# A change to a kernel

A Trainium2 kernel in raw Bass. Each change is traced through the code before it is run; then its result is given, and at the end why.

## The inputs

From the reference program:

~~~python
D_MODEL = 1024
BATCH = 1
SEQ = 256
DEPTH = 2
CHUNK = 64
N_MIXERS = 2
N_SB_LAYERS = (DEPTH + 1) // 2
N_RG_LAYERS = DEPTH // 2
SB_HEADS = 16
SB_HEAD_DIM = D_MODEL // SB_HEADS
Q_BLOCK = 128
RG_WIDTH = D_MODEL
RG_BLOCKS = 16
RG_BLOCK_DIM = RG_WIDTH // RG_BLOCKS
RG_CONV = 4
RG_C = 8.0
D_FF = 4 * D_MODEL
EPS = 1e-6
DEPTH_2 = 1
N_META = 16
CONV_CH = 512
CONV_KERNEL = 31
RWKV_WIDTH = 512
RWKV_HEAD = 64
RWKV_HEADS = RWKV_WIDTH // RWKV_HEAD
RANK_W = 64
RANK_A = 64
RANK_G = 128
N_BRANCH = 2
SHIFT_TOTAL = 3 * RWKV_WIDTH + RANK_W + RANK_A + RANK_G
IN_SPLITS = [CONV_CH, 2 * CONV_CH, 2 * CONV_CH + SHIFT_TOTAL]
IN_TOTAL = 2 * CONV_CH + SHIFT_TOTAL + N_BRANCH * D_MODEL
RWKV_SPLITS = [RWKV_WIDTH, 2 * RWKV_WIDTH, 3 * RWKV_WIDTH, 3 * RWKV_WIDTH + RANK_W, 3 * RWKV_WIDTH + RANK_W + RANK_A]
PEER_HEADS = 8
PEER_NKEYS = 128
PEER_EXPERTS = PEER_NKEYS * PEER_NKEYS
PEER_DHALF = 128
PEER_TOPK = 16
TOK_BLOCK = 256
RMS_EPS = 1e-6
LN_EPS = 1e-5
GN_EPS = 64e-5
def setup_inputs(seed=0):
    out = dict(first_inputs(seed))
    for name, value in second_inputs(seed + 1).items():
        if name != "x":
            out[name + "_2"] = value
    return out
def setup_inputs(seed=0):
    import zlib
    import numpy as np
    out = dict(_drawn_inputs(seed))
    spreads = {}
    factors = {'rg_conv_b': 2.675,
     'rg_b_a': 53.542,
     'rg_b_x': 25.585,
     'g_mix_2': 3.629,
     'conv_b_2': 28.884,
     'conv_ln_g_2': 40.568,
     'conv_ln_b_2': 43.136,
     'w_up_2': 6.665,
     'k_k_2': 18.789,
     'k_a_2': 3.194,
     'gn_g_2': 49.368,
     'gn_b_2': 47.184,
     'g_ffn_2': 25.792,
     'g_final_2': 31.603}
    for name, (base, spread) in spreads.items():
        noise = np.random.default_rng([zlib.crc32(name.encode()), seed]).standard_normal(out[name].shape)
        drawn = base * np.exp(spread * noise) if base else spread * noise
        out[name] = __import__('jax').numpy.asarray(drawn.astype(out[name].dtype))
    for name, factor in factors.items():
        out[name] = (out[name] * factor).astype(out[name].dtype)
    return out
~~~

## The kernel

This version passes the check below. Parts that the changes do not touch are left out, as marked.

~~~python
import math
import concourse.bass as bass
from concourse import mybir
from contextlib import ExitStack
F32 = mybir.dt.float32
F32R = mybir.dt.float32r
U32 = mybir.dt.uint32
ALU = mybir.AluOpType
ACT = mybir.ActivationFunctionType
AX = mybir.AxisListType
P = 128
D = 1024
KT = D // P
SEQ = 256
META = 16
# ... lines 16 to 18 left out
HD = 64
# ... lines 20 to 23 left out
RH = RW // HD
CH = 64
# ... lines 26 to 29 left out
PH = 8
NK = 128
TOPK = 16
SEL = PH * TOPK
EPS, LN_EPS, GN_EPS = 1e-6, 1e-5, 64e-5
DECAY = -math.exp(-0.5)
LEVELS = 6
# ... lines 37 to 44 stand in the diff
N_ROW_DMAS = 27
class Plan:
    def __init__(self):
        self.n, self.at, self.uses = 0, {}, [0] * BANKS
    def add(self, name, bank=None):
        b = self.n % BANKS if bank is None else bank
        self.n += 1
        self.at[name] = (self.n, b, self.uses[b])
        self.uses[b] += 1
    def loop(self, name, rounds, banks, more=0):
        self.at[name] = (self.n, list(banks), [self.uses[b] for b in banks])
# ... lines 56 to 58 left out
def make_plan():
    plan = Plan()
# ... lines 61 to 69 left out
        for tt in range(2):
# ... lines 71 to 108 left out
    for tt in range(3):
        for s in range(3):
            plan.add(f"nat{s}_{tt}")
    for tt in range(3):
# ... lines 113 to 116 left out
        for tt in range(3):
            plan.add(f"Y{lv}_{tt}")
        for tt in range(3):
# ... lines 120 to 122 left out
    for tt in range(3):
# ... lines 124 to 152 left out
    for m in range(5):
        for j in range(4 * m, min(4 * m + 4, 2 * PH)):
            plan.add(f"pq{j}")
        if m:
            plan.add(f"sc0_{m - 1}")
    by_act = [plan.at[f"pq{j}"][1] for j in range(2 * PH - 4, 2 * PH)]
    for tt in range(2):
        for j, name in enumerate(("xn", "hn")):
            for m in range(2):
                plan.add(f"{name}{tt}_{m}", by_act[2 * j + m])
# ... lines 163 to 168 stand in the diff
                      ("up1", 16), ("down1", 16), ("w_rwkv", 7), ("w_conv", 4), ("w_gate", 8),
                      ("rwkv_out", 2), ("conv_out", 2), ("wo2", 4), ("keys", 1), ("w_q", 8)):
    SLOTS[_name] = _at
    _at += _count
# ... lines 173 to 176 left out
UNITS_OF = []
# ... lines 178 to 208 left out
    for n, (s, _, _) in enumerate(UNITS_OF):
        rel[s] = (True, n + 1)
    return rel
def build(nc, x, norm_mix, norm_mlp, mlp_w1, mlp_w2, sb_w_qkv, sb_w_o, rg_w_in, rg_conv_w,
# ... lines 213 to 217 left out
    with ctx:
        def sb(name, shape, dt=F32):
            return ctx.enter_context(nc.sbuf_tensor(name, shape, dt))
        def sem(name):
            return ctx.enter_context(nc.semaphore(name))
        plan = make_plan()
        release = make_release(plan)
        used_at = make_used_at(plan)
        bank = [ctx.enter_context(nc.psum_tensor(f"bank{b}", [P, 512], F32)) for b in range(BANKS)]
# ... lines 227 to 234 left out
        ident = sb("ident", [P, P])
# ... lines 236 to 255 left out
        def overlay(*tensors):
            made, at = [], 0
            with ExitStack() as stack:
                for t in tensors:
                    if isinstance(t, int):
                        stack.enter_context(nc.sbuf_tensor(f"gap{at}_{t}", [P, t - at], F32))
                        at = t
                        continue
                    name, *shape = t
                    made.append([stack.enter_context(nc.sbuf_tensor(f"{name}_{part}", [P, *shape], F32R))
# ... lines 266 to 268 left out
        (w_a, m_hl), _ = overlay(("w_a", UNITS, KT * P), 10240, ("m", KT, SEQ))
        (u_hl,), SPLIT_END = overlay(2 * UNITS * KT * P, ("u", FF // P, SEQ))
        (y_hl, w_d, w_c), _ = overlay(("y", 2 * RT, SEQ), SPLIT_D, ("w_d", UNITS, KT * P), SPLIT_C,
                                      ("w_c", UNITS, KT * P))
        ARENA = 27942
        arena = sb("arena", [P, ARENA])
        def area(at, *shape):
            size = math.prod(shape)
            assert at + size <= ARENA, (at, shape)
            flat = arena[:, at:at + size]
            if len(shape) == 1:
                return flat
            if len(shape) == 2:
                return flat.rearrange("p (a b) -> p a b", b=shape[1])
            return flat.rearrange("p (a b c) -> p a b c", b=shape[1], c=shape[2])
# ... lines 284 to 303 left out
        Nm, NT, X, XT, Y, MT = (area(10296 + 1536 * j, 3, RH, CH) for j in range(6))
# ... lines 305 to 309 left out
        mix, mt2, ct = area(17464, KT, SEQ), area(19512, SEQ), area(19768, RT, SEQ)
        osq, orr = area(25894, RT, SEQ), area(26918, RT, SEQ)
        keyT, pq = area(0, 2 * PH, NK), area(2048, 2 * PH, SEQ)
        hnat, fnat = area(6840, 2, D), area(8888, 2, D)
# ... lines 314 to 338 stand in the diff
            if j < 12:
                return g_arena[:, j - 8, :]
            t = (sq if j < 14 else xT)[:].rearrange("p k n -> p (k n)")
            return t[:, (j % 2) * D:(j % 2 + 1) * D]
        consts_built, pool_chain, act_chain, dve_chain = map(sem, (
            "consts_built", "pool_chain", "act_chain", "dve_chain"))
        x_loaded, rows_loaded, bd_loaded, updown_loaded, gfin_loaded = map(sem, (
            "x_loaded", "rows_loaded", "bd_loaded", "updown_loaded", "gfin_loaded"))
        w_loaded = [sem(f"w_loaded{j}") for j in range(RING)]
        group_done = sem("group_done")
        bank_free = [sem(f"bank_free{b}") for b in range(BANKS)]
        x_ready, sq_ready, mean_ready, rs_ready, h_ready = map(sem, (
            "x_ready", "sq_ready", "mean_ready", "rs_ready", "h_ready"))
        lnz_ready, sp_ready, cum_done, w_ready, o_done, u_step = map(sem, (
            "lnz_ready", "sp_ready", "cum_done", "w_ready", "o_done", "u_step"))
        h_whole, h_high, w_high, w_split, gate_high, y_high, y_split, mix_high = map(sem, (
            "h_whole", "h_high", "w_high", "w_split", "gate_high", "y_high", "y_split", "mix_high"))
        mix_split = sem("mix_split")
        lam_ready, xc_ready, ri_ready, at_ready, m_ready, mroot_ready, y_ready = map(sem, (
            "lam_ready", "xc_ready", "ri_ready", "at_ready", "m_ready", "mroot_ready", "y_ready"))
        zf_ready, kks_ready, lw_ready, kkn_ready, ksq_ready, lp_ready, p_ready, rk_ready, kb_ready = map(sem, (
            "zf_ready", "kks_ready", "lw_ready", "kkn_ready", "ksq_ready", "lp_ready", "p_ready",
            "rk_ready", "kb_ready"))
        mt_ready, yc_ready, st_ready, owk_ready, osq_ready = map(sem, (
            "mt_ready", "yc_ready", "st_ready", "owk_ready", "osq_ready"))
        cy_ready, csq_ready, cin_ready, cin_sig, yb_in, mix_ready = map(sem, (
            "cy_ready", "csq_ready", "cin_ready", "cin_sig", "yb_in", "mix_ready"))
# ... lines 366 to 374 stand in the diff
            return slice(0, TOK) if j == 5 else slice(META, TOK)
        real = slice(META, TOK)
        block = ctx.enter_context(nc.Block())
        def wait_group(eng, name):
            n, b, _ = plan.at[name]
            eng.wait_ge(group_done, n)
            return bank[b]
        def free(name):
            return bank_free[plan.at[name][1]]
        def wait_out(eng, *names):
            for name in names:
                _, b, used = plan.at[name]
                eng.wait_ge(bank_free[b], used + 1)
        def raw_unit(n):
            s, half, kind = UNITS_OF[n]
            w = wring[:, s % RING, :].rearrange("p (k n) -> p k n", n=512 if kind == "wide" else 256)
            if kind == "rows":
                return w[:, 4 * half:4 * half + 4, :]
# ... lines 393 to 398 left out
        def _(sp_):
            def load(s, src, kt, cols):
                if s >= RING:
                    is_split, n = release[s - RING]
                    sp_.wait_ge(w_split if is_split else group_done, n)
                dst = wring[:, s % RING, 0:kt * cols].rearrange("p (k n) -> p k n", n=cols)
                sp_.dma_start(dst, src).then_inc(w_loaded[s % RING], 16)
# ... lines 406 to 431 left out
            for j in range(8):
                c0 = (D if j < 4 else 0) + 256 * (j % 4)
# ... lines 434 to 451 left out
        def _(pool):
            chain = [0]
            def link(ins):
                chain[0] += 1
                ins.then_inc(pool_chain, 1)
                pool.wait_ge(pool_chain, chain[0])
# ... lines 458 to 490 left out
            hs = head_sum[:].rearrange("p (b j) -> p b j", j=HD)
# ... lines 492 to 526 left out
            g.iota(io16[:], [[1, TOPK]], base=0, channel_multiplier=0,
# ... lines 528 to 533 left out
            for s_, w in ((0, rg_w_a), (1, rg_w_x)):
                wv = w[0].rearrange("(k two) i j -> two i k j", two=2)
                for half in range(2):
                    pool.dma_start(bd[half * HD:(half + 1) * HD, s_, :, half * HD:(half + 1) * HD],
                                   wv[half]).then_inc(bd_loaded, 16)
# ... lines 539 to 567 stand in the diff
            a = nc.scalar
            def link(ins):
                chain[0] += 1
                ins.then_inc(act_chain, 1)
                act.wait_ge(act_chain, chain[0])
            def row(t, at, v, r):
                act.dma_start(rows[at:at + r, t, :], v.rearrange("(r p) -> r p", p=P)).then_inc(rows_loaded, 16)
            for v, src in enumerate((norm_mix[0], norm_mix[1], norm_mlp[0], norm_mlp[1], norm_final)):
                row(0, v * KT, src, KT)
            for v in range(CONV):
                row(0, (5 + v) * KT, rg_conv_w[0, v], KT)
            for v, src in enumerate((rg_conv_b[0], rg_b_a[0], rg_b_x[0], rg_lambda[0], g_mix[0], g_ffn[0])):
                row(0, (9 + v) * KT, src, KT)
            act.dma_start(rows[0:CK * RT, 1, :],
                          conv_w[0].rearrange("t (r p) -> (t r) p", p=P)).then_inc(rows_loaded, 16)
            for v, src in enumerate((conv_b[0], conv_ln_g[0], conv_ln_b[0], w0[0], a0[0], k_k[0], k_a[0],
# ... lines 584 to 587 left out
            def split_high(count=1):
                for n in range(split[0], split[0] + count):
                    s = UNITS_OF[n][0]
                    act.wait_ge(w_loaded[s % RING], 16 * (s // RING + 1))
                    if n >= UNITS and n not in (range(UNIT["w_gate"], UNIT["w_gate"] + UNITS)):
                        act.wait_ge(group_done, used_at[n - UNITS])
                    a.activation(unit(n, 0), raw_unit(n), ACT.Copy).then_inc(w_high, 1)
                split[0] += count
            def split_mlp(layer):
                n0 = UNIT[f"up{layer}"]
                with act.Fori(0, MLP_UNITS // 8 - 1, 1) as i:
                    for n in range(n0 + UNITS, n0 + UNITS + 8):
                        s = UNITS_OF[n][0]
                        act.wait_ge(w_loaded[s % RING], i * 16 + 16 * (s // RING + 1))
                        act.wait_ge(group_done, i * 8 + used_at[n - UNITS])
# ... lines 603 to 726 left out
            for tt in range(3):
                n = CH if tt == 0 else P
                for s_ in range(3):
                    pb = wait_group(act, f"nat{s_}_{tt}")
                    a.activation(nat[s_][0:n, tt, :], pb[0:n, :], ACT.Copy,
                                 scale=-1.0 if s_ == 2 else 1.0).then_inc(free(f"nat{s_}_{tt}"), 1)
# ... lines 733 to 742 left out
            for c in range(NCH):
                p0 = CH * ((c - 1) % 2) if c else 0
                if c:
                    pb = wait_group(act, f"OA_{c}")
                    a.activation(owk[:, :, (c - 1) * CH:c * CH],
                                      pb[:, 0:RT * CH].rearrange("p (q t) -> p q t", t=CH), ACT.Copy).then_inc(free(f"OA_{c}"), 1)
                pb = wait_group(act, f"U_{c}")
                a.activation(Uc[p0:p0 + CH].rearrange("p h v -> p (h v)"), pb[p0:p0 + CH, :], ACT.Copy).then_inc(free(f"U_{c}"), 1)
# ... lines 751 to 761 left out
            a.activation(y_hl[0][:, 0:RT, :], owk, ACT.Copy).then_inc(y_high, 1)
# ... lines 763 to 768 left out
            a.activation(y_hl[0][:, RT:2 * RT, :], cy, ACT.Copy).then_inc(y_high, 1)
            gates(KT + KT // 2, KT // 2)
            split_high(UNITS)
            for m in range(KT):
                if m % 2:
                    split_high()
                act.wait_ge(mix_ready, m + 1)
                a.activation(h_hl[0][:, m, real], mix[:, m, :], ACT.Copy).then_inc(mix_high, 1)
            norm(6, whole=2, units=True)
            def finish(tt):
                act.wait_ge(y_ready2, 2 * tt + 1)
                a.activation(junk, yacc, ACT.Square, accum_out=fsq[:, 0:1]).then_inc(fsum_ready, 1)
                act.wait_ge(y_ready2, 2 * tt + 2)
                a.activation(fsq[:, 2:3], fsq[:, 1:2], ACT.Sqrt).then_inc(fsum_ready, 1)
            for m in range(2 * PH):
                pb = wait_group(act, f"pq{m}")
                if m < 2 * PH - UNITS:
                    split_high()
                a.activation(pq[:, m, :], pb[:, 0:SEQ], ACT.Copy).then_inc(free(f"pq{m}"), 1)
            for tt in range(2):
                for dst, nm in ((fnat, "xn"), (hnat, "hn")):
                    for m in range(2):
# ... lines 791 to 812 stand in the diff
            chain = [0]
            v = nc.vector
            def link(ins):
                chain[0] += 1
                ins.then_inc(dve_chain, 1)
                dve.wait_ge(dve_chain, chain[0])
            def mark(ins):
                chain[0] += 1
                ins.then_inc(dve_chain, 1)
            def settle():
                dve.wait_ge(dve_chain, chain[0])
# ... lines 824 to 827 left out
            def norm(j, gain=None, dst=hT):
# ... lines 829 to 838 left out
                for kt in range(KT):
                    ins = v.scalar_tensor_tensor(dst[:, kt, c], xT[:, kt, c], pc(gain, kt), rs[:, 0:n],
                                                 ALU.mult, ALU.mult)
                    ins.then_inc(h_whole if dst is hT else x_ready, 1)
# ... lines 843 to 1161 left out
            def split_branch(i):
                part = slice(RT * i, RT * (i + 1))
                dve.wait_ge(y_high, i + 1)
                v.tensor_tensor(y_hl[1][:, part, :], (owk, cy)[i], y_hl[0][:, part, :].bitcast(F32),
                                ALU.subtract).then_inc(y_split, 1)
# ... lines 1167 to 1192 left out
            for m in range(KT):
                dve.wait_ge(mix_high, m + 1)
                v.tensor_tensor(h_hl[1][:, m, real], mix[:, m, :], h_hl[0][:, m, real].bitcast(F32),
                                ALU.subtract).then_inc(mix_split, 1)
            residual([f"wo2{m}" for m in range(KT)])
            norm(6, 14)
            for m in range(4):
# ... lines 1200 to 1206 stand in the diff
                for r_ in range(src.shape[1]):
# ... lines 1208 to 1334 stand in the diff
            def open_bank(name):
                _, b, used = plan.at[name]
                if used:
                    pe.wait_ge(bank_free[b], used)
                return bank[b]
            def transposed(dst, src, n):
                return nc.tensor.transpose(dst, src, ident[0:n, 0:n])
            pe.wait_ge(consts_built, 1)
            pe.wait_ge(x_loaded, 32)
            for kt in range(KT):
                pb = open_bank(f"xT{kt}")
                cols = slice(kt * P, (kt + 1) * P)
                transposed(pb[:, 0:META], metanat[0:META, cols], META)
                for tt in range(2):
                    last = transposed(pb[:, META + tt * P:META + (tt + 1) * P], xnat[:, tt, cols], P)
                last.then_inc(group_done, 1)
# ... lines 1351 to 1354 left out
            transposed(pb[:, 256:256 + 10 * RT + ZT], rows[0:10 * RT + ZT, 2, :],
                       10 * RT + ZT).then_inc(group_done, 1)
            def norm(j):
                c = norm_cols(j)
                pb = open_bank(f"ms{j}")
                for kt in range(KT):
                    pe.wait_ge(sq_ready, KT * j + kt + 1)
                    last = mm(pb[:, 0:c.stop - c.start], mean_d[:], sq[:, kt, c], start=kt == 0, stop=kt == KT - 1)
                last.then_inc(group_done, 1)
# ... lines 1364 to 1373 left out
            def project(names, phase, moving, ready=None, first=0):
                for g_, name in enumerate(names):
# ... lines 1376 to 1380 left out
                    for kt in range(kts):
# ... lines 1382 to 1384 left out
                        last = products(pb[:, 0:r[0].shape[-1]],
# ... lines 1386 to 1399 left out
            for j in range(4):
                banks = [open_bank(f"v{j}_{tt}") for tt in range(2)]
                for half in range(2):
                    w = split_unit(UNIT["qkv"] + 2 * KT + 2 * j + half)
                    for tt in range(2):
                        for k in range(4):
                            kt = 4 * half + k
                            last = products(banks[tt][:, 0:256],
# ... lines 1408 to 1552 left out
            for c in range(NCH):
# ... lines 1554 to 1557 left out
                if c:
# ... lines 1559 to 1566 left out
                    for h in range(RH):
                        h_ = slice(HD * (h % 2), HD * (h % 2 + 1))
                        last = mm(pb[h_, CH * (h // 2):CH * (h // 2 + 1)], old[h_, h // 2, :], head(rZ, h, c),
# ... lines 1570 to 1574 left out
                for h in range(RH):
                    hc = slice(HD * h, HD * (h + 1))
                    mm(block(ps, h), nat[1][r_, tt, hc], nat[0][r_, tt, hc], start=h < 2, stop=False,
                       skip_group_check=True)
                pb = open_bank(f"U_{c}")
                pe.wait_ge(yc_ready, c + 1)
                for h in range(RH):
                    last = mm(pb[r_, CH * h:CH * (h + 1)], XT[r_, tt, h, :], Yc[r_, h, :], start=True, stop=True)
# ... lines 1583 to 1589 left out
                for h in range(RH):
                    last = mm(block(ps, h), nat[2][r_, tt, HD * h:HD * (h + 1)], Uc[r_, h, :],
                              start=False, stop=h >= RH - 2, skip_group_check=True)
                last.then_inc(group_done, 1)
                if c:
                    for h in range(RH):
                        last = mm(block(po, h), Uc[r_, h, :], G3[r_, tt - 1, h, :], start=False,
# ... lines 1597 to 1604 left out
            for name, src, ready in (("lm", cy, cy_ready), ("lv", ct, csq_ready)):
                pe.wait_ge(ready, 1)
                pb = open_bank(name)
                for m in range(RT):
                    last = mm(pb[:, 0:SEQ], mean_c[:], src[:, m, :], start=m == 0, stop=m == RT - 1)
                last.then_inc(group_done, 1)
                first = 0 if name == "lm" else KT
# ... lines 1612 to 1619 left out
            for m in range(4):
                pb = open_bank(f"key{m}")
                for j in range(4):
                    last = transposed(pb[:, j * P:(j + 1) * P], w[:, 4 * m + j, :], P)
                last.then_inc(group_done, 1)
            wait_out(pe, *[f"key{m}" for m in range(4)])
            def scores(tt, m):
                pb = open_bank(f"sc{tt}_{m}")
                wait_out(pe, *[f"pq{j}" for j in range(4 * m, 4 * m + 4)])
                for j in range(4):
                    last = mm(pb[:, j * P:(j + 1) * P], pq[:, 4 * m + j, tt * P:(tt + 1) * P],
                              keyT[:, 4 * m + j, :], start=True, stop=True)
                last.then_inc(group_done, 1)
            for m in range(5):
                if m < 4:
                    project([f"pq{j}" for j in range(4 * m, 4 * m + 4)], "w_q", h_real,
                            ready=h_wait(6) if m == 0 else None, first=4 * m)
                if m:
                    scores(0, m - 1)
            for tt in range(2):
                for name, src in (("xn", hT), ("hn", xT)):
                    for m in range(2):
                        pb = open_bank(f"{name}{tt}_{m}")
                        for j in range(4):
                            last = transposed(pb[:, j * P:(j + 1) * P],
                                              src[:, 4 * m + j, META + tt * P:META + (tt + 1) * P], P)
                        last.then_inc(group_done, 1)
# ... lines 1647 to 1666 stand in the diff
        'w_conv_out_2', 'mu_shift_2', 'w0_2', 'w_up_2', 'a0_2', 'a_up_2', 'g_up_2', 'k_k_2', 'k_a_2',
        'r_k_2', 'gn_g_2', 'gn_b_2', 'w_rwkv_out_2', 'w_o_2', 'g_ffn_2', 'w_q_2', 'sub_keys_2',
        'expert_u_2', 'expert_v_2', 'g_final_2']
def kernel(**inputs):
# ... lines 1671 to 1676 left out
    for name in _INS:
        a = _np.ascontiguousarray(inputs[name])
        arrays[f"in_{name}_dram"] = a
        args.append(nc.dram_tensor(f"in_{name}_dram", a.shape, _mybir.dt.from_np(a.dtype), kind="ExternalInput").ap())
    shape = (1, SEQ, D)
    args.append(nc.dram_tensor("out_0_dram", shape, _mybir.dt.float32, kind="ExternalOutput").ap())
# ... lines 1683 to 1685 left out
~~~

## The check

Each version is built for the chip and then run in the instruction-level simulator with its race detector on. The run must end, and the outputs must be finite and agree with the reference within bounds. A version can fail by a data race, a semaphore race, a deadlock, NaN or inf, wrong values, a read of memory that it has not written, or a refusal by the build. The simulator fills memory that was never written with NaN and refuses most reads of bytes that still belong to an earlier tile.

## Change 1, to the kernel above

~~~diff
--- before.py
+++ after.py
@@ -37,8 +37,10 @@
 RING = 4
 SLOT = 2048
 BANKS = 8
-PE_ROWS = (0, 3, 6, 8, 11, 14)
 GR = 16
+BLOCKS = 8
+BSEL = 32
+PE_SLOTS = tuple(range(1, GR, 2))
 UNITS = 4
 MLP_UNITS = 2 * 2 * FF // 256
 NEG = -3.0e38
@@ -163,6 +165,11 @@
     for m, b in enumerate(b for b in range(BANKS) if b not in by_act):
         plan.add(f"sc1_{m}", b)
     return plan
+def gather_row(b, which, r):
+    g = (2 * b + which) * BSEL + r
+    return g % GR, g // GR
+def pe_row(b, r):
+    return (b * BSEL + r) * len(PE_SLOTS) // GR
 SLOTS = {}
 _at = 0
 for _name, _count in (("qkv", 12), ("wo", 4), ("up0", 16), ("down0", 16), ("rg_in", 8), ("rg_o", 4),
@@ -314,25 +321,22 @@
         g_arena = area(10936, 4, D)
         sc, sc2 = area(15032, 2 * PH, NK), area(17080, 2 * PH, NK)
         cand, cand2 = area(19128, PH, TOPK * TOPK), area(21176, PH, TOPK * TOPK)
+        gfin = area(0, D)
         oh = cand2.rearrange("p h n -> p (h n)").rearrange("p (s k) -> p s k", k=TOPK)
         topv, topf = area(23224, 2 * PH, TOPK), area(23480, 2 * PH, TOPK)
         bv, rowf, colf, i1f, i2f = (area(23736 + 128 * j, PH, TOPK) for j in range(5))
         psm = area(24376, PH)
         gsel, dots, coef = (area(24388 + 256 * j, 2, SEL) for j in range(3))
-        dot16 = area(25156, GR)
-        coef16 = area(25172, GR)
         fsq = area(25188, 4)
         junk = area(25192, D)
         yacc = area(26216, D)
-        gfin = area(17080, D)
-        diag = area(2048, len(PE_ROWS), P)
+        diag = area(2048, len(PE_SLOTS), P)
         y_banks = [[bank[plan.at[f"{name}1_{m}"][1]] for m in range(2)] for name in ("xn", "hn")]
         io16 = sb("io16", [P, TOPK])
         topi = sb("topi", [P, 2 * PH, TOPK], U32)
         bi = sb("bi", [P, PH, TOPK], U32)
         bt, bt2 = sb("bt", [P, PH, TOPK], U32), sb("bt2", [P, PH, TOPK], U32)
         eidx = sb("eidx", [P, 2, SEL], U32)
-        eix = [sb(f"eix{h}", [P, GR], U32) for h in range(2)]
         def grow(j):
             if j < 8:
                 return wring[:, j // 2, (j % 2) * D:(j % 2 + 1) * D]
@@ -366,9 +370,9 @@
         io_ready, eidx_ready, gsel_ready, gsel_exp = map(sem, (
             "io_ready", "eidx_ready", "gsel_ready", "gsel_exp"))
         row_loaded = [sem(f"row_loaded{j}") for j in range(GR)]
-        rows_free, eix_copied, slot_seen, dot_saved, coef_copied, dots_ready, gelu_ready = map(sem, (
-            "rows_free", "eix_copied", "slot_seen", "dot_saved", "coef_copied", "dots_ready", "gelu_ready"))
-        diag_ready, pe_used, y_step = map(sem, ("diag_ready", "pe_used", "y_step"))
+        slot_free = [sem(f"slot_free{j}") for j in range(GR)]
+        slot_seen, dots_ready, gelu_ready, coef_ready, diag_ready = map(sem, (
+            "slot_seen", "dots_ready", "gelu_ready", "coef_ready", "diag_ready"))
         y_ready2, fsum_ready, fin_ready, out_written = map(sem, (
             "y_ready2", "fsum_ready", "fin_ready", "out_written"))
         def norm_cols(j):
@@ -539,29 +543,22 @@
             split_low(UNIT["rg_in"] + UNITS + 1, 3 * KT - UNITS - 1)
             split_low_mlp(1)
             split_low(UNIT["w_rwkv"], N_UNITS - UNIT["w_rwkv"])
-            for tt in range(2):
+            pool.wait_ge(group_done, plan.at["hn1_1"][0])
+            for b in range(BLOCKS):
+                tt, m = b // 4, b % 4
+                pool.wait_ge(eidx_ready, b + 1)
+                pool.sem_inc(slot_seen, 1)
                 for which, table in ((0, expert_u), (1, expert_v)):
-                    first = (2 * tt + which) * (SEL // GR)
-                    if which == 0 and tt == 0:
-                        pool.wait_ge(group_done, plan.at["hn1_1"][0])
-                    with pool.Fori(0, SEL // GR // 2, 1) as i:
-                        if which == 0:
-                            pool.wait_ge(eidx_ready, i + (4 * tt + 1))
+                    for r in range(BSEL):
+                        j, before = gather_row(b, which, r)
+                        if before:
+                            pool.wait_ge(slot_free[j], before)
                             pool.sem_inc(slot_seen, 1)
-                        for half in range(2):
-                            r16 = i * (2 * GR) + (first + half) * GR
-                            pool.wait_ge(rows_free, r16 + 1)
-                            pool.sem_inc(slot_seen, 1)
-                            g.tensor_copy(eix[half][:], eidx[:, tt, bass.ds(i * (2 * GR) + half * GR, GR)]
-                                          ).then_inc(eix_copied, 1)
-                            pool.wait_ge(eix_copied, i * 2 + (first + half + 1))
-                            for j in range(GR):
-                                pool.wait_ge(rows_free, r16 + (j + 1))
-                                pool.sem_inc(slot_seen, 1)
-                                g.indirect_dma_start(
-                                    out=grow(j), out_offset=None, in_=table[0],
-                                    in_offset=bass.IndirectOffsetOnAxis(ap=eix[half][:, j:j + 1], axis=0)
-                                ).then_inc(row_loaded[j], 16)
+                        c = BSEL * m + r
+                        g.indirect_dma_start(
+                            out=grow(j), out_offset=None, in_=table[0],
+                            in_offset=bass.IndirectOffsetOnAxis(ap=eidx[:, tt, c:c + 1], axis=0)
+                        ).then_inc(row_loaded[j], 16)
         @block.scalar
         def _(act):
             chain = [0]
@@ -791,22 +788,27 @@
                         pb = wait_group(act, f"{nm}{tt}_{m}")
                         a.activation(dst[:, tt, 512 * m:512 * (m + 1)], pb[:, :], ACT.Copy).then_inc(free(f"{nm}{tt}_{m}"), 1)
             wait_group(act, "sc1_3")
-            for tt in range(2):
-                for m in range(4):
-                    act.wait_ge(gsel_ready, 4 * tt + m + 1)
-                    g3 = gsel[:, tt, 2 * TOPK * m:2 * TOPK * (m + 1)]
-                    a.activation(g3, g3, ACT.Exp).then_inc(gsel_exp, 1)
-                if tt:
-                    act.wait_ge(eidx_ready, 8)
-                    act.dma_start(gfin, g_final.partition_broadcast(P)).then_inc(gfin_loaded, 16)
+            act.dma_start(gfin, g_final.partition_broadcast(P)).then_inc(gfin_loaded, 16)
+            def exponents(b):
+                act.wait_ge(gsel_ready, b + 1)
+                g3 = gsel[:, b // 4, BSEL * (b % 4):BSEL * (b % 4 + 1)]
+                a.activation(g3, g3, ACT.Exp).then_inc(gsel_exp, 1)
+            exponents(0)
+            for b in range(BLOCKS):
+                if b + 1 < BLOCKS:
+                    exponents(b + 1)
+                tt, c0 = b // 4, BSEL * (b % 4)
+                act.wait_ge(dots_ready, b + 1)
+                a.activation(coef[:, tt, c0:c0 + BSEL], dots[:, tt, c0:c0 + BSEL], ACT.Gelu).then_inc(gelu_ready, 1)
+                act.wait_ge(coef_ready, b + 1)
+                for r in range(BSEL):
+                    j, before = gather_row(b, 1, r)
+                    if j in PE_SLOTS:
+                        act.wait_ge(slot_free[j], before)
+                        a.activation(diag[:, pe_row(b, r) % len(PE_SLOTS), :], ident[:], ACT.Copy,
+                                     scale=coef[:, tt, c0 + r:c0 + r + 1]).then_inc(diag_ready, 1)
+                if b == 3:
                     finish(0)
-                act.wait_ge(dots_ready, tt + 1)
-                a.activation(coef[:, tt, :], dots[:, tt, :], ACT.Gelu).then_inc(gelu_ready, 1)
-                with act.Fori(0, SEL // GR, 1) as i:
-                    act.wait_ge(coef_copied, i + (SEL // GR * tt + 1))
-                    for k, j in enumerate(PE_ROWS):
-                        a.activation(diag[:, k, :], ident[:], ACT.Copy,
-                                     scale=coef16[:, j:j + 1]).then_inc(diag_ready, 1)
             finish(1)
         @block.vector
         def _(dve):
@@ -1200,7 +1202,7 @@
                 pb = wait_group(dve, f"key{m}")
                 v.tensor_copy(keyT[:, 4 * m:4 * m + 4, :].rearrange("p a n -> p (a n)"),
                               pb[:, :]).then_inc(free(f"key{m}"), 1)
-            def top16(vals, idx, src, rest):
+            def first8(vals, idx, src, rest):
                 for r_ in range(src.shape[1]):
                     mark(v.max(vals[:, r_, 0:8], src[:, r_, :]))
                 settle()
@@ -1208,127 +1210,132 @@
                     mark(v.max_index(idx[:, r_, 0:8], vals[:, r_, 0:8], src[:, r_, :]))
                     mark(v.match_replace(rest[:, r_, :], vals[:, r_, 0:8], src[:, r_, :], NEG))
                 settle()
-                for r_ in range(src.shape[1]):
+            def second8(vals, idx, rest):
+                for r_ in range(rest.shape[1]):
                     mark(v.max(vals[:, r_, 8:16], rest[:, r_, :]))
                 settle()
-                for r_ in range(src.shape[1]):
+                for r_ in range(rest.shape[1]):
                     mark(v.max_index(idx[:, r_, 8:16], vals[:, r_, 8:16], rest[:, r_, :]))
                 settle()
-            def choose(tt, m):
+            def choose(b, part):
+                tt, m, n = b // 4, b % 4, BSEL
                 hs, hc = slice(2 * m, 2 * m + 2), slice(4 * m, 4 * m + 4)
-                pb = wait_group(dve, f"sc{tt}_{m}")
-                link(v.tensor_copy(sc[:, hc, :].rearrange("p a n -> p (a n)"), pb[:, :]))
-                dve.sem_inc(free(f"sc{tt}_{m}"), 1)
-                top16(topv[:, hc], topi[:, hc], sc[:, hc], sc2[:, hc])
-                mark(v.tensor_copy(topf[:, hc], topi[:, hc]))
-                for h in (2 * m, 2 * m + 1):
-                    mark(v.tensor_tensor(cand[:, h, :].rearrange("p (i j) -> p i j", j=TOPK),
-                                         topv[:, 2 * h, :].unsqueeze(2).broadcast_to([P, TOPK, TOPK]),
-                                         topv[:, 2 * h + 1, :].unsqueeze(1).broadcast_to([P, TOPK, TOPK]), ALU.add))
+                if part == 0:
+                    pb = wait_group(dve, f"sc{tt}_{m}")
+                    link(v.tensor_copy(sc[:, hc, :].rearrange("p a n -> p (a n)"), pb[:, :]))
+                    dve.sem_inc(free(f"sc{tt}_{m}"), 1)
+                    first8(topv[:, hc], topi[:, hc], sc[:, hc], sc2[:, hc])
+                elif part == 1:
+                    second8(topv[:, hc], topi[:, hc], sc2[:, hc])
+                    mark(v.tensor_copy(topf[:, hc], topi[:, hc]))
+                    for h in (2 * m, 2 * m + 1):
+                        mark(v.tensor_tensor(cand[:, h, :].rearrange("p (i j) -> p i j", j=TOPK),
+                                             topv[:, 2 * h, :].unsqueeze(2).broadcast_to([P, TOPK, TOPK]),
+                                             topv[:, 2 * h + 1, :].unsqueeze(1).broadcast_to([P, TOPK, TOPK]),
+                                             ALU.add))
+                    settle()
+                elif part == 2:
+                    first8(bv[:, hs], bi[:, hs], cand[:, hs], cand2[:, hs])
+                    second8(bv[:, hs], bi[:, hs], cand2[:, hs])
+                elif part == 3:
+                    g3 = gsel[:, tt, :].rearrange("p (h s) -> p h s", s=TOPK)[:, hs]
+                    link(v.tensor_tensor(g3, bv[:, hs], bv[:, hs, 0:1].broadcast_to([P, 2, TOPK]), ALU.subtract))
+                    dve.sem_inc(gsel_ready, 1)
+                    mark(v.tensor_scalar(bt[:, hs], bi[:, hs], 4, None, ALU.logical_shift_right))
+                    mark(v.tensor_scalar(bt2[:, hs], bi[:, hs], TOPK - 1, None, ALU.bitwise_and))
+                    settle()
+                    mark(v.tensor_copy(rowf[:, hs], bt[:, hs]))
+                    mark(v.tensor_copy(colf[:, hs], bt2[:, hs]))
+                    settle()
+                    index_of(m, rowf, 0, i1f)
+                else:
+                    index_of(m, colf, 1, i2f)
+                    i1, i2 = (t[:, hs].rearrange("p h s -> p (h s)") for t in (i1f, i2f))
+                    link(v.scalar_tensor_tensor(i1, i1, float(NK), i2, ALU.mult, ALU.add))
+                    link(v.tensor_copy(eidx[:, tt, n * m:n * (m + 1)], i1))
+                    dve.sem_inc(eidx_ready, 1)
+            def index_of(m, src, half, dst):
+                n, hs = BSEL, slice(2 * m, 2 * m + 2)
+                o_ = oh[:, n * m:n * (m + 1), :]
+                link(v.tensor_tensor(o_, src[:, hs].rearrange("p h s -> p (h s)").unsqueeze(2).broadcast_to([P, n, TOPK]),
+                                     io16[:].unsqueeze(1).broadcast_to([P, n, TOPK]), ALU.is_equal))
+                for h in range(2):
+                    oo = o_[:, TOPK * h:TOPK * (h + 1), :]
+                    mark(v.tensor_tensor(oo, oo, topf[:, 4 * m + 2 * h + half, :].unsqueeze(1).broadcast_to(
+                        [P, TOPK, TOPK]), ALU.mult))
                 settle()
-                top16(bv[:, hs], bi[:, hs], cand[:, hs], cand2[:, hs])
-                g3 = gsel[:, tt, :].rearrange("p (h s) -> p h s", s=TOPK)[:, hs]
-                link(v.tensor_tensor(g3, bv[:, hs], bv[:, hs, 0:1].broadcast_to([P, 2, TOPK]), ALU.subtract))
-                dve.sem_inc(gsel_ready, 1)
-                mark(v.tensor_scalar(bt[:, hs], bi[:, hs], 4, None, ALU.logical_shift_right))
-                mark(v.tensor_scalar(bt2[:, hs], bi[:, hs], TOPK - 1, None, ALU.bitwise_and))
-                settle()
-                mark(v.tensor_copy(rowf[:, hs], bt[:, hs]))
-                mark(v.tensor_copy(colf[:, hs], bt2[:, hs]))
-                settle()
-                n = 2 * TOPK
-                for src, half, dst in ((rowf, 0, i1f), (colf, 1, i2f)):
-                    o_ = oh[:, n * m:n * (m + 1), :]
-                    link(v.tensor_tensor(o_, src[:, hs].rearrange("p h s -> p (h s)").unsqueeze(2).broadcast_to([P, n, TOPK]),
-                                         io16[:].unsqueeze(1).broadcast_to([P, n, TOPK]), ALU.is_equal))
-                    for h in range(2):
-                        oo = o_[:, TOPK * h:TOPK * (h + 1), :]
-                        mark(v.tensor_tensor(oo, oo, topf[:, 4 * m + 2 * h + half, :].unsqueeze(1).broadcast_to(
-                            [P, TOPK, TOPK]), ALU.mult))
+                link(v.tensor_reduce(dst[:, hs].rearrange("p h s -> p (h s)"), o_, AX.X, ALU.add))
+            def dot_row(b, r):
+                tt, c = b // 4, BSEL * (b % 4) + r
+                j, before = gather_row(b, 0, r)
+                dve.wait_ge(row_loaded[j], 16 * (before + 1))
+                ins = v.tensor_tensor_reduce(out=junk, in0=grow(j), in1=fnat[:, tt, :], scale=1.0, scalar=0.0,
+                                             op0=ALU.mult, op1=ALU.add, accum_out=dots[:, tt, c:c + 1])
+                ins.then_inc(slot_free[j], 1)
+                dve.wait_ge(slot_free[j], before + 1)
+            def share(b):
+                tt, c0 = b // 4, BSEL * (b % 4)
+                g3 = gsel[:, tt, c0:c0 + BSEL].rearrange("p (h s) -> p h s", s=TOPK)
+                dve.wait_ge(gsel_exp, b + 1)
+                link(v.tensor_reduce(psm[:, 0:2], g3, AX.X, ALU.add))
+                link(v.reciprocal(psm[:, 0:2], psm[:, 0:2]))
+                link(v.tensor_tensor(g3, g3, psm[:, 0:2].unsqueeze(2).broadcast_to([P, 2, TOPK]), ALU.mult))
+                dve.wait_ge(gelu_ready, b + 1)
+                link(v.tensor_tensor(coef[:, tt, c0:c0 + BSEL], coef[:, tt, c0:c0 + BSEL],
+                                     gsel[:, tt, c0:c0 + BSEL], ALU.mult))
+                dve.sem_inc(coef_ready, 1)
+            def sum_row(b, r):
+                tt, c = b // 4, BSEL * (b % 4) + r
+                j, before = gather_row(b, 1, r)
+                if j in PE_SLOTS:
+                    return
+                dve.wait_ge(row_loaded[j], 16 * (before + 1))
+                v.scalar_tensor_tensor(yacc, grow(j), coef[:, tt, c:c + 1], yacc, ALU.mult,
+                                       ALU.add).then_inc(slot_free[j], 1)
+                dve.wait_ge(slot_free[j], before + 1)
+            def finish(tt, part):
+                if part == 0:
+                    j, before = gather_row(4 * tt + 3, 1, BSEL - 1)
+                    dve.wait_ge(slot_free[j], before + 1)
+                    for half in range(2):
+                        y_ = yacc[:, 512 * half:512 * (half + 1)]
+                        mark(v.tensor_tensor(y_, y_, y_banks[tt][half][:, :], ALU.add))
                     settle()
-                    link(v.tensor_reduce(dst[:, hs].rearrange("p h s -> p (h s)"), o_, AX.X, ALU.add))
-                i1, i2 = (t[:, hs].rearrange("p h s -> p (h s)") for t in (i1f, i2f))
-                link(v.scalar_tensor_tensor(i1, i1, float(NK), i2, ALU.mult, ALU.add))
-                link(v.tensor_copy(eidx[:, tt, n * m:n * (m + 1)], i1))
-            def share(tt):
-                g3 = gsel[:, tt, :].rearrange("p (h s) -> p h s", s=TOPK)
-                dve.wait_ge(gsel_exp, 4 * (tt + 1))
-                link(v.tensor_reduce(psm, g3, AX.X, ALU.add))
-                link(v.reciprocal(psm, psm))
-                link(v.tensor_tensor(g3, g3, psm.unsqueeze(2).broadcast_to([P, PH, TOPK]), ALU.mult))
-            def dot_rounds(tt, r0, count):
-                first = 2 * tt * (SEL // GR) + r0
-                with dve.Fori(0, count, 1) as i:
-                    for j in range(GR):
-                        dve.wait_ge(row_loaded[j], i * 16 + 16 * (first + 1))
-                        v.tensor_tensor_reduce(out=junk, in0=grow(j), in1=fnat[:, tt, :], scale=1.0, scalar=0.0,
-                                               op0=ALU.mult, op1=ALU.add,
-                                               accum_out=dot16[:, j:j + 1]).then_inc(rows_free, 1)
-                        dve.wait_ge(rows_free, i * GR + (GR * (first + 1) + j + 1))
-                    v.tensor_copy(dots[:, tt, bass.ds(i * GR + r0 * GR, GR)], dot16).then_inc(dot_saved, 1)
-                    dve.wait_ge(dot_saved, i + (SEL // GR * tt + r0 + 1))
-            def sum_rounds(tt, r0, count):
-                first = (2 * tt + 1) * (SEL // GR) + r0
-                n, round0 = len(PE_ROWS), SEL // GR * tt + r0
-                with dve.Fori(0, count, 1) as i:
-                    v.tensor_copy(coef16, coef[:, tt, bass.ds(i * GR + r0 * GR, GR)]).then_inc(coef_copied, 1)
-                    dve.wait_ge(coef_copied, i + (round0 + 1))
-                    for j in range(GR):
-                        if j in PE_ROWS:
-                            continue
-                        dve.wait_ge(row_loaded[j], i * 16 + 16 * (first + 1))
-                        ins = v.scalar_tensor_tensor(yacc, grow(j), coef16[:, j:j + 1], yacc, ALU.mult, ALU.add)
-                        if j - 1 in PE_ROWS:
-                            k = PE_ROWS.index(j - 1)
-                            ins.then_inc(y_step, 1)
-                            dve.wait_ge(y_step, i * n + (n * round0 + k + 1))
-                            dve.wait_ge(pe_used, i * n + (n * round0 + k + 1))
-                            dve.sem_inc(rows_free, 2)
-                        else:
-                            ins.then_inc(rows_free, 1)
-                            dve.wait_ge(rows_free, i * GR + (GR * (first + 1) + j + 1))
-            def pick(tt, m):
-                choose(tt, m)
-                dve.sem_inc(eidx_ready, 1)
+                    dve.sem_inc(y_ready2, 1)
+                elif part == 1:
+                    dve.wait_ge(fsum_ready, 2 * tt + 1)
+                    link(v.tensor_scalar(fsq[:, 1:2], fsq[:, 0:1], 1.0 / D, EPS, ALU.mult, ALU.add))
+                    link(v.reciprocal(fsq[:, 1:2], fsq[:, 1:2]))
+                    dve.sem_inc(y_ready2, 1)
+                else:
+                    dve.wait_ge(fsum_ready, 2 * tt + 2)
+                    dve.wait_ge(gfin_loaded, 16)
+                    link(v.scalar_tensor_tensor(yacc, yacc, fsq[:, 2:3], gfin, ALU.mult, ALU.mult))
+                    dve.sem_inc(fin_ready, 1)
             dve.wait_ge(io_ready, 1)
-            pick(0, 0)
-            dve.sem_inc(rows_free, GR)
-            pick(0, 1)
-            for tt in range(2):
-                wait_out(dve, *[f"{nm}{tt}_{m}" for nm in ("xn", "hn") for m in range(2)])
-                if tt == 0:
-                    for m in range(4):
-                        dot_rounds(0, 2 * m, 2)
-                        if m < 2:
-                            pick(0, m + 2)
-                else:
-                    dot_rounds(1, 0, SEL // GR)
+            for part in range(5):
+                choose(0, part)
+            for b in range(BLOCKS):
+                if b % 4 == 0:
+                    wait_out(dve, *[f"{nm}{b // 4}_{m}" for nm in ("xn", "hn") for m in range(2)])
+                for r in range(BSEL):
+                    dot_row(b, r)
+                    if r % 7 == 6 and b + 1 < BLOCKS:
+                        choose(b + 1, r // 7)
+                    if b == 4 and r in (2, 8, 16):
+                        finish(0, (2, 8, 16).index(r))
                 dve.sem_inc(dots_ready, 1)
-                share(tt)
-                dve.wait_ge(gelu_ready, tt + 1)
-                link(v.tensor_tensor(coef[:, tt, :], coef[:, tt, :], gsel[:, tt, :], ALU.mult))
-                if tt:
-                    dve.wait_ge(out_written, 16 * tt)
-                link(v.memset(yacc, 0.0))
-                if tt == 0:
-                    for m in range(4):
-                        sum_rounds(0, 2 * m, 2)
-                        pick(1, m)
-                else:
-                    sum_rounds(1, 0, SEL // GR)
-                for half in range(2):
-                    y_ = yacc[:, 512 * half:512 * (half + 1)]
-                    mark(v.tensor_tensor(y_, y_, y_banks[tt][half][:, :], ALU.add))
-                settle()
-                dve.sem_inc(y_ready2, 1)
-                dve.wait_ge(fsum_ready, 2 * tt + 1)
-                link(v.tensor_scalar(fsq[:, 1:2], fsq[:, 0:1], 1.0 / D, EPS, ALU.mult, ALU.add))
-                link(v.reciprocal(fsq[:, 1:2], fsq[:, 1:2]))
-                dve.sem_inc(y_ready2, 1)
-                dve.wait_ge(fsum_ready, 2 * tt + 2)
-                dve.wait_ge(gfin_loaded, 16)
-                link(v.scalar_tensor_tensor(yacc, yacc, fsq[:, 2:3], gfin, ALU.mult, ALU.mult))
-                dve.sem_inc(fin_ready, 1)
+                if b + 1 < BLOCKS:
+                    choose(b + 1, 4)
+                share(b)
+                if b == 4:
+                    dve.wait_ge(out_written, 16)
+                if b % 4 == 0:
+                    link(v.memset(yacc, 0.0))
+                for r in range(BSEL):
+                    sum_row(b, r)
+            for part in range(3):
+                finish(1, part)
         @block.tensor
         def _(pe):
             mm = nc.tensor.matmul
@@ -1647,20 +1654,24 @@
             for m in range(4):
                 scores(1, m)
             wait_out(pe, *[f"{name}1_{m}" for name in ("xn", "hn") for m in range(2)])
-            n = len(PE_ROWS)
-            for tt in range(2):
-                for half in range(2):
-                    mm(y_banks[tt][half][:, :], ident[:], hnat[:, tt, 512 * half:512 * (half + 1)],
-                       start=True, stop=True)
-                first = (2 * tt + 1) * (SEL // GR)
-                with pe.Fori(0, SEL // GR, 1) as i:
-                    for k, j in enumerate(PE_ROWS):
-                        pe.wait_ge(diag_ready, i * n + (n * (SEL // GR) * tt + k + 1))
-                        pe.wait_ge(row_loaded[j], i * 16 + 16 * (first + 1))
-                        for half in range(2):
-                            last = mm(y_banks[tt][half][:, :], diag[:, k, :], grow(j)[:, 512 * half:512 * (half + 1)],
-                                      start=False, stop=True, skip_group_check=True)
-                        last.then_inc(pe_used, 1)
+            for b in range(BLOCKS):
+                tt = b // 4
+                if b % 4 == 0:
+                    for half in range(2):
+                        mm(y_banks[tt][half][:, :], ident[:], hnat[:, tt, 512 * half:512 * (half + 1)],
+                           start=True, stop=True)
+                for r in range(BSEL):
+                    j, before = gather_row(b, 1, r)
+                    if j not in PE_SLOTS:
+                        continue
+                    n = pe_row(b, r)
+                    pe.wait_ge(diag_ready, n + 1)
+                    pe.wait_ge(row_loaded[j], 16 * (before + 1))
+                    for half in range(2):
+                        last = mm(y_banks[tt][half][:, :], diag[:, n % len(PE_SLOTS), :],
+                                  grow(j)[:, 512 * half:512 * (half + 1)], start=False, stop=True,
+                                  skip_group_check=True)
+                    last.then_inc(slot_free[j], 1)
 _INS = ['x', 'norm_mix', 'norm_mlp', 'mlp_w1', 'mlp_w2', 'sb_w_qkv', 'sb_w_o', 'rg_w_in', 'rg_conv_w',
         'rg_conv_b', 'rg_w_a', 'rg_b_a', 'rg_w_x', 'rg_b_x', 'rg_lambda', 'rg_w_o', 'norm_final',
         'meta_tokens_2', 'g_mix_2', 'w_in_2', 'conv_w_2', 'conv_b_2', 'conv_ln_g_2', 'conv_ln_b_2',
~~~

### Trace

1. The diff, hunk by hunk.
 - Constants: `PE_ROWS` becomes `PE_SLOTS` (the eight odd slots); `BLOCKS = 8`, `BSEL = 32`.
 - `gather_row` and `pe_row` number the gathers and the diag rows.
 - Areas: `gfin` moves to 0, `diag` grows to 8 x 128 at 2048; `dot16`, `coef16` and `eix` go.
 - Semaphores: `slot_free[16]` and `coef_ready` come; `rows_free`, `pe_used`, `y_step` and others go.
 - Pool: static gathers straight from `eidx`, gated by `slot_free[j]`.
 - ACT: loads `gfin`, then per block exp, Gelu and diag, with `finish(0)` after b = 3.
 - DVE: `choose` is cut into five parts and spread over the dots of the previous block; `share` and `sum_row` are per block.
 - PE: static matmuls on odd slots, which increment `slot_free`.

2. Row numbering. `g = (2 * b + which) * BSEL + r`, so j = r % 16 and before = 4b + 2·which + r // 16. Block 0 dots: r = 0 gives (0, 0), r = 31 gives (15, 1). Block 0 sums: r = 0 gives (0, 2). Block 7, which 1, r = 31 gives (15, 31). Every slot is used 32 times, one `slot_free` increment per use, and `wait_ge(slot_free[j], before)` before a gather is exact. `row_loaded[j]` reaches 16·(before + 1), and gather k+1 of a slot is issued only after use k was released, so no two gathers on one semaphore are in flight.

3. Diag rows. `pe_row(b, r)` is (32b + r) // 2; for odd r, its value modulo 8 is (j - 1) / 2, so slot j always owns one diag column block. Can ACT overwrite a diag that PE still reads? ACT waits `slot_free[j]` for `before`, which includes the previous PE use of slot j. For b = 0, r = 17: before = 3, and the third increment comes from PE's matmul of r = 1. That closes it. `diag_ready` counts 16 per block, the same as n + 1.

4. Areas. `gfin` at 0..1024 lies on `keyT` (0..2048), and `diag` at 2048..3072 lies on `pq` (2048..6144). Their last readers are PE's `scores(1, 3)`. ACT has `wait_group(act, "sc1_3")` ahead of both writes, so the old tenants are finished. That wait is now a link that needs following, because of what else stands behind it.

5. Operands. `eidx[:, tt, c:c + 1]` is a [P, 1] U32 column in SBUF, as `eix[half][:, j:j + 1]` was. Who writes it first? `choose(b, 4)` with `link`, then `eidx_ready`, for which Pool waits at b + 1. The first gathers also wait for `hn1_1`, after which PE no longer reads `xT` (slots 14 and 15).

6. What must happen before `sc1_3`? The banks follow from the plan. Let s be the bank of `pq0`. Consecutive adds give: pq0-3 at s..s+3, pq4-7 at s+4..s+7, sc0_0 at s, pq8-11 at s+1..s+4, sc0_1 at s+5, pq12-15 at s+6, s+7, s, s+1, sc0_2 at s+2, sc0_3 at s+3 (m = 4 adds no pq). So `by_act` is {s+6, s+7, s, s+1}, and `sc1_m` takes the other four: {s+2, s+3, s+4, s+5}, whatever s is. Those four hold sc0_2, sc0_3, pq11 and sc0_1 as latest tenants.

7. PE's `scores(1, m)` begins with `open_bank`, which does `pe.wait_ge(bank_free[b], used)`, with `used` counting every earlier tenant. PE can therefore issue all four sc1 groups only after sc0_1, sc0_2 and sc0_3 have been released. The release of an sc0 bank is `dve.sem_inc(free(f"sc{tt}_{m}"), 1)`, now inside `choose(b, 0)` with b = m. So `sc1_3` in `group_done` requires `choose(1, 0)`, `choose(2, 0)` and `choose(3, 0)`.

8. When does DVE reach those? Before the loop: `choose(0, 0..4)`. At b = 0: after r = 6 `choose(1, 0)`, after r = 13, 20, 27 its parts 1 to 3, then part 4. `choose(2, 0)` stands in b = 1 after r = 6, and `choose(3, 0)` in b = 2. Between them, at the end of b = 0, stands `share(0)`, with `dve.wait_ge(gsel_exp, b + 1)`, that is at least 1, and then `gelu_ready` at least 1.

9. Who increments `gsel_exp`? Only `exponents(b)` on ACT. ACT's order is: copies of xn and hn, `wait_group(act, "sc1_3")`, the `gfin` DMA, `exponents(0)`. ACT therefore waits for sc1_3; PE waits in `open_bank` for the bank of sc0_2 or sc0_3; its release is in `choose(2, 0)` or `choose(3, 0)`; DVE stands in `share(0)` and waits for ACT. Is there another increment of these banks? An sc0 bank has the one consumer, `choose`, and a surplus would break every count of `used`; nothing printed gives one. The cycle is closed.

10. Did the earlier version have it? There the DVE ran `pick(0, 0)`, `pick(0, 1)`, and `pick(0, 2)`, `pick(0, 3)` between dot rounds, all ahead of `share(0)`. Each `pick` released its sc0 bank, so PE could finish sc1_3 and ACT could pass. The change moved two releases behind the first `share` and left ACT's wait in place. The order was sound; now it is not.

11. Can the dots of block 0 reach `share(0)`? Pool needs `hn1_1`; PE transposes xn and hn before `scores(1, m)`, on by_act banks that hold pq12-15 and their tt = 0 copies, all released by ACT (sc0_0 in bank s was released by `choose(0, 0)`). So gathers run, the 32 dots finish, and DVE arrives and stops. Pool's which = 1 gathers for block 0 need only `slot_free` 2 and 3; those for r ≥ 16 wait for sums that never run.

12. The rest, briefly. At b = 4, `finish(0, 0)` after r = 2 lets ACT run `a.activation(junk, yacc, ACT.Square, ...)` while `dot_row(4, 3)` writes `junk` on DVE. Does a wait lie between? DVE waits for `fsum_ready` only at r = 8. Two engines write `junk` unordered: a further fault, but in block 4, beyond the stop in block 0.

13. `oh` lies on `cand2`: `index_of` for m uses columns 512m to 512m + 511, which is the range of heads 2m and 2m + 1, in DVE order after part 2 is settled. No clash with the other engines.

14. Weighing. The cycle DVE → ACT → PE → DVE follows from program order on three queues and holds on every schedule. It is met at the end of block 0. The `junk` race comes only in block 4. Forecast: the kernel deadlocks, with DVE in `share(0)`, ACT at `sc1_3` and PE at the opening of an sc1 bank.

Verdict before the run: it deadlocks (chance of passing: 3 in 100).

### Result

The version deadlocked.

~~~text
DeadlockException: Deadlock detected!
simulate(): machine quiescent with 8 timeline(s) still parked — deadlock:
  Core 0: DVE waits for ACT, ACT waits for PE, PE waits for DVE.
  The program has branches, so an instruction said to be still to come may never run.
  Core 0: DVE is stuck at I-7408 (TensorReduce, kernel.py:1280): gsel_exp (Sem172) is 0 and must be >= 1. ACT I-4774 (Activation, kernel.py:795) would add 1, but comes 2 instructions after I-4772, where ACT is stuck; 7 more instructions would add to it.
  Core 0: ACT is stuck at I-4772 (DMACopy, kernel.py:791): group_done (Sem113) is 462 and must be >= 466. PE I-15566 (Matmult, kernel.py:1637) would add 1, but comes 5 instructions after I-15561, where PE is stuck; 3 more instructions would add to it.
  Core 0: PE is stuck at I-15561 (EventSemaphore, just before kernel.py:1637): bank_free4 (Sem118) is 49 and must be >= 50. DVE I-7492 (EventSemaphore, just before kernel.py:1207) would add 1, but comes 62 instructions after I-7408, where DVE is stuck; 1 more instruction would add to it.
  Core 0: SP is stuck at I-389 (DMACopy, kernel.py:453): fin_ready (Sem212) is 0 and must be >= 1. DVE I-8260 (EventSemaphore, just before kernel.py:1272) would add 1, but comes 687 instructions after I-7408, where DVE is stuck; 1 more instruction would add to it.
  Core 0: PL is stuck at I-1136 (EventSemaphore, just before kernel.py:558): slot_free0 (Sem189) is 2 and must be >= 3. DVE I-7421 (TensorScalarPtr, kernel.py:1293) would add 1, but comes 8 instr
~~~

## Trying a fix

Steps 7 to 9 found it. `gsel_exp` 0 is `share(0)`, `group_done` 462 of 466 ACT's `sc1_3` wait, `bank_free4` 49 of 50 PE opening `sc1_0`. The sc0 banks must be emptied before `share(0)`. Step 12's `junk` race is mended too. The Pool entry is cut.

~~~diff
--- before.py
+++ after.py
@@ -330,4 +330,5 @@
         fsq = area(25188, 4)
         junk = area(25192, D)
+        act_junk = area(D, D)
         yacc = area(26216, D)
         diag = area(2048, len(PE_SLOTS), P)
@@ -775,5 +776,5 @@
             def finish(tt):
                 act.wait_ge(y_ready2, 2 * tt + 1)
-                a.activation(junk, yacc, ACT.Square, accum_out=fsq[:, 0:1]).then_inc(fsum_ready, 1)
+                a.activation(act_junk, yacc, ACT.Square, accum_out=fsq[:, 0:1]).then_inc(fsum_ready, 1)
                 act.wait_ge(y_ready2, 2 * tt + 2)
                 a.activation(fsq[:, 2:3], fsq[:, 1:2], ACT.Sqrt).then_inc(fsum_ready, 1)
@@ -1218,11 +1219,15 @@
                     mark(v.max_index(idx[:, r_, 8:16], vals[:, r_, 8:16], rest[:, r_, :]))
                 settle()
+            def take(b):
+                tt, m = b // 4, b % 4
+                pb = wait_group(dve, f"sc{tt}_{m}")
+                link(v.tensor_copy(sc[:, 4 * m:4 * m + 4, :].rearrange("p a n -> p (a n)"), pb[:, :]))
+                dve.sem_inc(free(f"sc{tt}_{m}"), 1)
             def choose(b, part):
                 tt, m, n = b // 4, b % 4, BSEL
                 hs, hc = slice(2 * m, 2 * m + 2), slice(4 * m, 4 * m + 4)
                 if part == 0:
-                    pb = wait_group(dve, f"sc{tt}_{m}")
-                    link(v.tensor_copy(sc[:, hc, :].rearrange("p a n -> p (a n)"), pb[:, :]))
-                    dve.sem_inc(free(f"sc{tt}_{m}"), 1)
+                    if b == 0 or tt:
+                        take(b)
                     first8(topv[:, hc], topi[:, hc], sc[:, hc], sc2[:, hc])
                 elif part == 1:
@@ -1316,4 +1321,6 @@
             for part in range(5):
                 choose(0, part)
+            for b in range(1, 4):
+                take(b)
             for b in range(BLOCKS):
                 if b % 4 == 0:
~~~

DVE now empties `sc0_1` to `sc0_3` into their own parts of `sc` before any wait on `gsel_exp`, so PE can finish `sc1_3`. Release counts stay the same. `act_junk` takes columns 1024 to 2047, the half of `keyT` beside `gfin`, which ACT first writes after `sc1_3`. Left-out tenants of `sc` and semaphore ordering in the blocks that never ran remain the risk; the printed slot counts balance. Chance of passing: 82 in 100.

The patched version passed the check.

The run confirms that the cycle is gone; the patched version was not run on a chip. The patch cures the fault. `take(2)` and `take(3)` are the hoists that break it; `take(1)` could have stayed in `choose(1, 0)`, which already precedes `share(0)`. Given up is only the spreading of the three copies over the dots of blocks 0 to 2. No run tested `act_junk` alone, so the need for it rests on the code.

## Why change 1 failed

A bank release must not stand behind a wait that the engine needing the bank can help satisfy only once it has that bank. The rule comes from the code's own waits and the message. Before the change, all four tt = 0 picks stood ahead of `share(0)`, and DVE waited for `fsum_ready` before the dots that next wrote `junk`.

A chip would hang too (not run): the Trainium skill's page on debugging hangs names an unsatisfiable set of semaphore waits as a usual cause.

The trace in hindsight. The forecast was right. Steps 6 to 10 decided it: the bank arithmetic, the release inside `choose`, and ACT's wait ahead of `exponents(0)`. Step 9 left open "sc0_2 or sc0_3"; the message's bank 4 and 462 settle it as sc0_2 at sc1_0. Step 11's claim that the gathers for r ≥ 16 wait for sums that never run is borne out by Pool at `slot_free0`, 2 against 3. Step 12's second fault, both engines writing `junk` in block 4, follows from the code but no run showed it; the patched version does not have it, since ACT writes `act_junk` there.

To carry over. When a change spreads one engine's work over later blocks, find each bank release that moved with it, and check that no engine must pass a wait needing that release before it gives the signal the moved work now stands behind.
